# A change to a kernel

A Trainium2 kernel in raw Bass. Each change is traced through the code before it is run; then its result is given, and at the end why.

## The inputs

From the reference program:

~~~python
D_MODEL = 1024
BATCH = 1
SEQ = 1024
DEPTH = 1
DEC_BATCH = 8
DEC_SEQ = 1
PAST_LEN = 2048
PAGE_SIZE = 128
HEAD_DIM = 64
GLA_HEADS = 4
GLA_LOWRANK = 16
GLA_TAU = 16.0
GLA_CHUNK = 64
NSA_HEADS = 8
NSA_KV_HEADS = 2
NSA_GROUP = NSA_HEADS // NSA_KV_HEADS
CMP_BLOCK = 32
CMP_STRIDE = 16
CMP_HIDDEN = 64
SEL_BLOCK = 64
SEL_RATIO = SEL_BLOCK // CMP_STRIDE
SEL_TOPK = 16
WINDOW = 512
NSA_QBLOCK = 128
FORCE_SCORE = 1.0e4
MLSTM_HEADS = 4
MLSTM_CHUNK = 64
CONV_WIDTH = 4
D_FF = 4 * D_MODEL
EPS = 1e-6
GLA_W = GLA_HEADS * HEAD_DIM
NSA_W = NSA_HEADS * HEAD_DIM
KV_W = NSA_KV_HEADS * HEAD_DIM
MLSTM_W = MLSTM_HEADS * HEAD_DIM
MIX_W = GLA_W + NSA_W + MLSTM_W
IN_SPLITS = (GLA_W, GLA_W, GLA_W, GLA_W, GLA_LOWRANK,
             NSA_W, KV_W, KV_W, KV_W, KV_W, KV_W, KV_W, 3 * NSA_HEADS,
             MLSTM_W, MLSTM_W, MLSTM_HEADS, MLSTM_HEADS, MLSTM_W)
IN_W = sum(IN_SPLITS)
kernel_name = 'hybrid_gla_nsa_mlstm_step'
~~~

The reference program's inputs, by name, type and shape:

~~~text
x_prompt: float32 [1, 1024, 1024]
x_sample: float32 [8, 1, 1024]
cache_nsa_kv: float32 [1, 160, 128, 4, 2, 64]
cache_nsa_win: float32 [1, 8, 512, 2, 2, 64]
state_gla: float32 [1, 8, 4, 64, 64]
state_mlstm_c: float32 [1, 8, 4, 64, 64]
state_mlstm_n: float32 [1, 8, 4, 64]
state_mlstm_m: float32 [1, 8, 4]
state_mlstm_conv: float32 [1, 8, 3, 256]
page_table: int32 [8, 16]
norm1_g: float32 [1, 1024]
w_in: float32 [1, 1024, 3120]
gla_a_w: float32 [1, 16, 256]
gla_a_b: float32 [1, 256]
gla_norm_g: float32 [1, 64]
nsa_qk_g: float32 [1, 4, 64]
nsa_gate_b: float32 [1, 24]
cmp_pe: float32 [1, 2, 32, 64]
cmp_w1: float32 [1, 2, 32, 64, 64]
cmp_b1: float32 [1, 2, 64]
cmp_w2: float32 [1, 2, 64, 64]
cmp_b2: float32 [1, 2, 64]
ml_conv_w: float32 [1, 4, 256]
ml_conv_b: float32 [1, 256]
ml_wq: float32 [1, 4, 64, 64]
ml_wk: float32 [1, 4, 64, 64]
ml_gate_b: float32 [1, 2, 4]
ml_norm_g: float32 [1, 64]
ml_skip: float32 [1, 256]
w_out: float32 [1, 1024, 1024]
norm2_g: float32 [1, 1024]
w_up: float32 [1, 1024, 4096]
w_down: float32 [1, 4096, 1024]
~~~

## The kernel

This version passes the check below. Parts that the changes do not touch are left out, as marked.

~~~python
import concourse.bass as bass
from concourse import mybir
from contextlib import ExitStack
F32 = mybir.dt.float32
F32R = mybir.dt.float32r
U32 = mybir.dt.uint32
I32 = mybir.dt.int32
ACT = mybir.ActivationFunctionType
ALU = mybir.AluOpType
AX = mybir.AxisListType
ds = bass.ds
P = 128
D = 1024
T = 1024
NS = 8
TT = T + NS
# ... lines 17 to 33 left out
    def sem(name):
        held.append(nc.alloc_semaphore(f"{stage}_{name}"))
        return held[-1]
# ... lines 37 to 42 left out
        last = nc.tensor.matmul(out, wL, mH, start=False, stop=(k == n - 1))
# ... lines 44 to 48 left out
NCH = T // CH
NB = T // 16 - 1
# ... lines 51 to 57 left out
def project_and_prepare(nc, io, keep):
    x_p = io["x_prompt"].rearrange("b t d -> (b t) d")
    x_s = io["x_sample"].rearrange("b t d -> (b t) d")
    w_in = io["w_in"].rearrange("l d n -> (l d) n").rearrange("(k p) n -> p k n", p=P)
    xTd = io["xT"].rearrange("(k p) t -> p k t", p=P)
    zT, zS = io["zT"], io["zS"]
    ident, ones, eps, hold = keep["ident"], keep["ones"], keep["eps"], keep["hold"]
# ... lines 65 to 73 left out
    with ExitStack() as ctx:
        sb = lambda n, s, d=F32: ctx.enter_context(nc.sbuf_tensor(n, s, d))
        sem = semaphores(nc, ctx, "project")
# ... lines 77 to 87 left out
        gbias, ngb, b1 = sb("gbias", [4, 2]), sb("ngb", [P, 1])[32:56, :], sb("b1", [64, 2])
        peT = sb("peT", [P, 64])
        hi, hid, sg = (sb(n, [64, 2, 2, 64]) for n in ("hi", "hid", "sg"))
        ksq, krt = sb("ksq", [64, 2, 64]), sb("krt", [64, 2, 64])
        A, B, C, V, E = (hold[:, at:at + n] for at, n in ((HOLD_A, 6912), (HOLD_B, 2080), (HOLD_C, 2048), (HOLD_D, 4096), (HOLD_E, 4128)))
# ... lines 93 to 106 left out
        w1 = V[:, :].rearrange("p (s a r b e) -> p s a r b e", s=2, a=2, r=8, b=2)
        Z = [ctx.enter_context(nc.psum_tensor(f"pz{i}", [P, 512], F32)) for i in range(3)]
        L = [ctx.enter_context(nc.psum_tensor(f"pl{i}", [P, 512], F32)) for i in range(3)]
# ... lines 110 to 123 left out
        cb_done, cb_ready, hid_done, hi_copied, hid_ready, act_sig, act_ready = (
            sem(n) for n in ("cb_done", "cb_ready", "hid_done", "hi_copied", "hid_ready", "act_sig", "act_ready"))
# ... lines 126 to 132 left out
        with nc.Block() as block:
            @block.gpsimd
            def _(pool):
                nc.gpsimd.memset(ident[:, :], 0.0).then_inc(const_ready, 1)
                nc.gpsimd.memset(ones[:, :], 1.0)
                nc.gpsimd.memset(eps[:, :], EPS).then_inc(const_ready, 1)
# ... lines 139 to 162 left out
            def _(sp):
                def load_weights(s):
                    sp.wait_ge(wL_ready, s)
                    sp.dma_start(raw[:, :, :], w_in[:, :, COLUMNS[s]:COLUMNS[s] + P]).then_inc(raw_in, 16)
# ... lines 167 to 177 left out
                for at, n, to in GATES:
                    sp.dma_start(raw[:, :, to:to + n], w_in[:, :, at:at + n]).then_inc(raw_in, 16)
# ... lines 180 to 194 left out
                sp.dma_start(gbias[:, :], io["ml_gate_b"].rearrange("l k h -> h (l k)")).then_inc(small_in, 16)
# ... lines 196 to 238 left out
                sp.dma_start(io["w1S"][:, :], V[:, :]).then_inc(out_done, 16)
# ... lines 240 to 280 left out
            def _(pe):
# ... lines 282 to 426 left out
                pe.wait_ge(hid_ready, 1)
# ... lines 428 to 442 left out
                nc.tensor.matmul(L[2][0:64, 0:2 * NB], w2[:, 0, :], hid[:, 0, :, 0:NB], start=True, stop=True).then_inc(kc_done, 1)
# ... lines 444 to 510 left out
            def _(act):
# ... lines 512 to 529 left out
                def high_rows(t):
# ... lines 531 to 534 left out
                    nc.scalar.activation(rstd[:, t * P:t * P + n], SUM[:, 0:n], ACT.Sqrt,
                                         scale=1.0 / D, bias=eps[:, :]).then_inc(rms_ready, 1)
# ... lines 537 to 582 left out
                def roots(n):
                    for third in range(NT):
                        act.wait_ge(ssq_done, 3 * n + third + 1)
                        nc.scalar.activation(qt[:, n % 2, cols[third]], L[third][:, 0:TC], ACT.Sqrt,
                                             scale=1.0 / HD, bias=eps[:, :]).then_inc(rt_ready, 1)
# ... lines 588 to 629 left out
                nc.scalar.activation(R[64:68, :], fc, ACT.Exp).then_inc(rows_ready, 1)
                nc.scalar.activation(R[96:100, :], mm[:, 1:1 + T], ACT.Exp, scale=-1.0).then_inc(rows_ready, 1)
# ... lines 632 to 647 left out
                for slot in range(2):
                    act.wait_ge(hid_ready, slot + 1)
# ... lines 650 to 656 left out
                kv = L[2][0:64, 0:2 * NB].rearrange("p (h n) -> p h n", h=2)
                nc.scalar.activation(kcmp[:, :, 0:NB], kv, ACT.Identity, bias=b2[:, 0:1]).then_inc(kc_copied, 1)
                nc.scalar.activation(ksq[:, :, 0:NB], kv, ACT.Square, bias=b2[:, 0:1]).then_inc(kc_copied, 1)
# ... lines 660 to 663 left out
                nc.scalar.activation(krt[:, :, 0:NB], L[1][0:64, 0:2 * NB].rearrange("p (h n) -> p h n", h=2), ACT.Sqrt,
                                     scale=1.0 / HD, bias=eps[0:64, :]).then_inc(krt_ready, 1)
# ... lines 666 to 715 left out
            def _(dve):
# ... lines 717 to 799 left out
                def hidden_sum(slot):
# ... lines 801 to 803 left out
                    last.then_inc(hid_ready, 1)
# ... lines 805 to 956 left out
FULL, WIN, CMP = 1, 2, 0
# ... lines 958 to 971 left out
        self.freed, self.bank = [], []
        last_user = [-1] * 4
        ring = 0
        for u, (i, kv, heads) in enumerate(self.units):
# ... lines 976 to 998 left out
        self.by_act = [sum(1 for g in range(n) if g % 2 == 0) for n in range(len(self.groups) + 1)]
# ... lines 1000 to 1017 left out
def load_decode(sp, io, at, loaded):
    q2, ksn, kwn, v_new, gates, gbias, pages = (at[k] for k in ("q2", "ksn", "kwn", "v_new", "gates", "gbias", "pages"))
    for p in range(NPAGE):
        sp.dma_start(pages[p * 8:p * 8 + 8, :], io["page_table"][:, p:p + 1].rearrange("s a -> a s").broadcast_to([8, NS])).then_inc(loaded, 16)
    for h in range(2):
        rows = slice(h * 64, h * 64 + 64)
        sp.dma_start(q2[rows, :, :], io["qkT"][h * 256:h * 256 + 256, T:TT].rearrange("(g d) s -> d g s", d=64)).then_inc(loaded, 16)
# ... lines 1025 to 1030 left out
    for s in range(NS):
        sp.dma_start(gates[8 * s:8 * s + 8, :], io["zS"][s, NG:NG + 24].rearrange("(r b) -> r b", b=3)).then_inc(loaded, 16)
        sp.dma_start(gbias[8 * s:8 * s + 8, :], io["nsa_gate_b"][0, :].rearrange("(r b) -> r b", b=3)).then_inc(loaded, 16)
def attend_prompt(nc, io, keep, at_dec):
# ... lines 1035 to 1037 left out
    with ExitStack() as ctx:
        sb = lambda n, s, d=F32: ctx.enter_context(nc.sbuf_tensor(n, s, d))
        sem = semaphores(nc, ctx, "attend")
# ... lines 1041 to 1057 left out
        S = ctx.enter_context(nc.psum_tensor("pS", [P, 4 * 512], F32))
# ... lines 1059 to 1069 left out
        def tile_of(u):
            i, kv, heads = sched.units[u]
            return 2 * i + kv
        def weights_at(u, h, branch, c=0):
            i, kv, heads = sched.units[u]
            return ((h - heads[0]) * (TILES(i, FULL) + TILES(i, WIN)) + (0 if branch == FULL else TILES(i, FULL)) + c) * P
        with nc.Block() as block:
            @block.gpsimd
            def _(pool):
# ... lines 1079 to 1106 left out
                def scale_sliding(s):
                    u, branch, heads = sched.steps[s]
                    i, kv, _ = sched.units[u]
# ... lines 1110 to 1127 left out
            def _(sp):
# ... lines 1129 to 1132 left out
                keys = io["qkT"][4 * P:6 * P, 0:T].rearrange("(n d) t -> d n t", d=64)
                for part, cols in enumerate((slice(0, 2 * P), slice(2 * P, T))):
                    for at in (0, 64):
                        sp.dma_start(kraw[at:at + 64, :, cols], keys[:, :, cols]).then_inc(k_in[part], 16)
# ... lines 1137 to 1146 left out
            def _(pe):
                pe.wait_ge(masks_r, 1)
                pe.wait_ge(c_split, 1)
                def score(s):
                    u, branch, heads = sched.steps[s]
                    i, kv, _ = sched.units[u]
# ... lines 1153 to 1173 left out
                    keys = kv if branch == FULL else kv + 2
# ... lines 1175 to 1197 left out
                def turn(n):
                    u, kind, pair = sched.groups[n]
                    i, kv, heads = sched.units[u]
# ... lines 1201 to 1207 left out
                    if n >= 2:
                        by_act, by_dve = sched.copied(n - 1)
                        pe.wait_ge(copied_a if n % 2 == 0 else copied_v, by_act if n % 2 == 0 else by_dve)
# ... lines 1211 to 1222 left out
                def weigh(n):
                    u, kind, pair = sched.groups[n]
                    i, kv, heads = sched.units[u]
                    by_act, by_dve = sched.copied(n + 1)
                    pe.wait_ge(copied_a if n % 2 == 0 else copied_v, by_act if n % 2 == 0 else by_dve)
# ... lines 1228 to 1265 left out
            def _(act):
# ... lines 1267 to 1284 left out
                def exponentials(s):
                    u, branch, heads = sched.steps[s]
                    i, kv, _ = sched.units[u]
                    act.wait_ge(nm_ready, s + 1)
                    bank = S[:, sched.bank[s] * 512:]
                    if branch == CMP:
# ... lines 1291 to 1293 left out
                        for h in range(4):
                            last = nc.scalar.activation(pc[t % 2][:, h, :], bank[:, h * P:(h + 1) * P], ACT.Exp, bias=nm[:, s % 4, h:h + 1],
# ... lines 1296 to 1301 left out
                    for k, h in enumerate(heads):
                        at = weights_at(u, h, branch)
                        last = nc.scalar.activation(pm[:, u % 2, at:at + w], bank[:, k * w:(k + 1) * w], ACT.Exp, bias=nm[:, s % 4, k:k + 1],
# ... lines 1305 to 1313 left out
                def copy_out(t):
                    i, kv = t // 2, t % 2
# ... lines 1316 to 1320 left out
                    nc.scalar.activation(oT[:, kv * 2:kv * 2 + 2, i * P:(i + 1) * P],
# ... lines 1322 to 1345 left out
            def _(dve):
# ... lines 1347 to 1349 left out
                def low_first_keys():
                    cols = slice(0, 2 * P)
# ... lines 1352 to 1362 left out
                def row_max(s):
                    u, branch, heads = sched.steps[s]
                    i, kv, _ = sched.units[u]
# ... lines 1366 to 1375 left out
                def scale_head(s):
                    u, branch, heads = sched.steps[s]
                    i, kv, _ = sched.units[u]
                    dve.wait_ge(p_ready, s + 1)
                    if branch == CMP:
# ... lines 1381 to 1385 left out
                        for h in range(4):
                            gate = (kv * 4 + h) * 3 + CMP
# ... lines 1388 to 1391 left out
                    own = slice(heads[0], heads[-1] + 1)
# ... lines 1393 to 1395 left out
                    for h in heads:
                        at, gate = weights_at(u, h, FULL), (kv * 4 + h) * 3 + FULL
# ... lines 1398 to 1438 left out
L = 2048
# ... lines 1440 to 1444 left out
def gla_and_gather(nc, io, keep, at):
    ident, vnat, decay, onat = (keep[k] for k in ("ident", "v_nat", "decay", "onat"))
    q2, gbias, qbd, q64, gates, rows_of, of_rows, idx, sTa, hid, G = (
        at[k] for k in ("q2", "gbias", "qbd", "q64", "gates", "rows_of", "of_rows", "idx", "sTa", "hid", "G"))
    zT = io["zT"]
    cache = io["cache_nsa_kv"].rearrange("l n (g r) k h d -> (l n g) (r k h d)", r=8)
    with ExitStack() as ctx:
        sb = lambda n, s, d=F32: ctx.enter_context(nc.sbuf_tensor(n, s, d))
        sem = semaphores(nc, ctx, "gla")
        spare = keep["rows_nat"][:, :, :].rearrange("p i c -> p (i c)")
        dd = [spare[:, n * HP * 9 * P:(n + 1) * HP * 9 * P].rearrange("p (k l t) -> p k l t", k=HP, l=9) for n in range(2)]
        kd = [spare[:, 2 * HP * 9 * P:2 * HP * 9 * P + HP * 8 * P].rearrange("p (k l t) -> p k l t", k=HP, l=8), sb("kd1", [P, HP, 8, P])]
        zq = sb("zq", [P, 2, 4, P])
        eb = sb("eb", [P, 2, HP])
# ... lines 1459 to 1465 stand in the diff
        tr = keep["hs"][:, :, :, :].rearrange("p i h e -> p (i h e)")[:, 0:4 * 512].rearrange("p (a b) -> p a b", a=4)
        sc = ctx.enter_context(nc.psum_tensor("prs", [P, 1024], F32))
        ps = [ctx.enter_context(nc.psum_tensor(f"pr{i}", [P, 512], F32)) for i in range(6)]
# ... lines 1469 to 1488 stand in the diff
            sem("kt_done"), sem("kt_copied"), sem("og_done"), sem("og_copied"), sem("dl_done"), sem("g_updated"))
        with nc.Block() as block:
            @block.sync
            def _(sp):
# ... lines 1493 to 1502 stand in the diff
                        load_z(s + 1)
                    for half in range(2):
                        sp.wait_ge(gathered[half], 16 * (s + 1))
                        sp.dma_start(io["vS"][s, :, half * 8:half * 8 + 8, :].rearrange("p r (h d) -> p r h d", h=2),
                                     kv[half][:, :, 3, :, :]).then_inc(v_stored[half], 16)
# ... lines 1508 to 1510 left out
            def _(pool):
                def gather(s, half):
                    if s:
                        pool.wait_ge(f_done, NFILL * (s - 1) + 6 * half + 6)
                        pool.wait_ge(v_stored[half], 16 * s)
                    nc.gpsimd.indirect_dma_start(out=rows[:, half, :], out_offset=None, in_=cache,
                                                 in_offset=bass.IndirectOffsetOnAxis(ap=idx[:, half, s:s + 1].bitcast(U32), axis=0)
                                                 ).then_inc(gathered[half], 16)
                def keys(c):
                    pool.wait_ge(factors, c + 1)
                    pool.wait_ge(z_in[c % 2], 16 * (c // 2 + 1))
                    if c >= 2:
                        pool.wait_ge(og_done, c - 1)
                    nc.gpsimd.tensor_tensor(kd[c % 2][:, :, :, :], zq[:, c % 2, 2:4, :].unsqueeze(2).broadcast_to([P, HP, 8, P]),
                                            dd[c % 2][:, :, 0:8, :], ALU.mult).then_inc(keyed, 1)
                gather(0, 0)
                gather(0, 1)
                nc.gpsimd.memset(qbd[:, :, :], 0.0)
                nc.gpsimd.memset(rows_of[:, :], 1.0)
                nc.gpsimd.memset(of_rows[:, :], 1.0)
# ... lines 1531 to 1536 stand in the diff
                nc.gpsimd.affine_select(out=of_rows[:, :], in_=of_rows[:, :], compare_op=ALU.is_ge, fill=0.0,
                                        base=0, pattern=[[1, NR]], channel_multiplier=-4)
                nc.gpsimd.affine_select(out=lvl[:, 7, :].bitcast(I32), in_=lvl[:, 7, :].bitcast(I32), compare_op=ALU.is_equal, fill=0,
                                        base=0, pattern=[[1, P]], channel_multiplier=-1)
# ... lines 1541 to 1544 left out
                last.then_inc(masked, 1)
                pool.wait_ge(masked, 1)
                nc.gpsimd.affine_select(out=rows_of[:, :], in_=rows_of[:, :], compare_op=ALU.is_ge, fill=0.0,
                                        base=3, pattern=[[4, 16]], channel_multiplier=-1)
                nc.gpsimd.affine_select(out=of_rows[:, :], in_=of_rows[:, :], compare_op=ALU.is_ge, fill=0.0,
                                        base=3, pattern=[[-1, NR]], channel_multiplier=4)
                for l in range(NL):
# ... lines 1552 to 1554 left out
                    last = nc.gpsimd.affine_select(out=v, in_=v, compare_op=ALU.is_gt, fill=0,
                                                   base=half, pattern=[[2 * half, nb], [0, half]], channel_multiplier=-1)
                last.then_inc(masked, 1)
                pool.wait_ge(masked, 2)
                for l in range(NL):
                    half = 1 << l
                    v = lvl[:, l, :].bitcast(I32).rearrange("p (b h c) -> p b h c", h=2, c=half)[:, :, 1, :]
                    nb = P // (2 * half)
# ... lines 1563 to 1573 stand in the diff
                    half, f = n // 6, n % 6
                    if f == 0:
                        pe.wait_ge(gathered[half], 16 * (s + 1))
                    if NFILL * s + n >= 2:
# ... lines 1578 to 1614 stand in the diff
                        pe.wait_ge(sc_used, 8 * c + l)
                    for hp in range(HP):
                        for side in range(2):
                            rws = slice(side * 64, side * 64 + 64)
                            k, q = ((zq[rws, c % 2, 2 + hp, :], zq[rws, c % 2, hp, :]) if l == NL else
                                    (kd[c % 2][rws, hp, l, :], dd[c % 2][rws, hp, l, :]))
                            last = nc.tensor.matmul(side_sc[:, side, hp, :], k, q, start=True, stop=True)
                    last.then_inc(sc_done, 1)
# ... lines 1623 to 1629 left out
                def keys_by_values(c):
                    pe.wait_ge(kt_copied, c + 1)
                    for hp in range(HP):
                        last = nc.tensor.matmul(dl[:, hp * P:(hp + 1) * P], kn[:, hp, :], vnat[:, c, hp * P:(hp + 1) * P],
                                                start=True, stop=True)
# ... lines 1635 to 1640 stand in the diff
                    for h in range(4):
                        nc.tensor.matmul(og[:, h * 64:(h + 1) * 64], pT[:, h % 2, h // 2, :], vnat[:, c, h * 64:(h + 1) * 64], start=(h == 0), stop=False)
                    for hp in range(HP):
# ... lines 1644 to 1660 stand in the diff
                        if n == 5:
# ... lines 1662 to 1671 stand in the diff
                    if done >= 4:
# ... lines 1673 to 1682 stand in the diff
                def decays(c):
                    nc.scalar.drain()
                    nc.scalar.activation(dd[c % 2][:, :, :, :], dd[c % 2][:, :, :, :], ACT.Exp, scale=-1.0 / 16.0).then_inc(factors, 1)
                sizes(0)
                decays(0)
                for it in range(NCH + 1):
                    for n in range(NFILL if it < NCH else 6):
# ... lines 1690 to 1696 stand in the diff
                        if n == 6:
                            act.wait_ge(kt_done, it + 1)
                            nc.scalar.activation(kn[:, :, :], kt[:, 0:2 * P].rearrange("p (k c) -> p k c", k=2), ACT.Copy).then_inc(kt_copied, 1)
                        if n == 8 and it + 1 < NCH:
# ... lines 1701 to 1706 stand in the diff
                    b = decay[:, :, c * P:(c + 1) * P]
                    for l in levels:
                        if l < NL:
                            half = 1 << l
                            nb = P // (2 * half)
                            blocks = b.rearrange("p k (b w) -> p k b w", w=2 * half)
                            last = nc.vector.tensor_tensor(dd[c % 2][:, :, l, :].rearrange("p k (b w) -> p k b w", w=2 * half), blocks,
                                                           blocks[:, :, :, half - 1:half].broadcast_to([P, HP, nb, 2 * half]), ALU.subtract)
                        elif l == KEND:
                            last = nc.vector.tensor_tensor(dd[c % 2][:, :, KEND, :], b, b[:, :, P - 1:P].broadcast_to([P, HP, P]), ALU.subtract)
                        else:
                            last = nc.vector.tensor_copy(dd[c % 2][:, :, QIN, :], b)
                    return last
                def queries(c):
                    q = zq[:, c % 2, 0:2, :]
                    dve.wait_ge(z_in[c % 2], 16 * (c // 2 + 1))
                    nc.vector.tensor_scalar(q, q, HD ** -0.5, None, ALU.mult)
                    dve.wait_ge(factors, c + 1)
                    nc.vector.tensor_copy(eb[:, c % 2, :].unsqueeze(2), dd[c % 2][:, :, QIN, P - 1:P])
                    nc.vector.drain()
                    dve.wait_ge(keyed, c + 1)
                    nc.vector.tensor_tensor(dd[c % 2][:, :, QIN, :], q, dd[c % 2][:, :, QIN, :], ALU.mult)
                    nc.vector.tensor_tensor(dd[c % 2][:, :, 0:NL, :], q.unsqueeze(2).broadcast_to([P, HP, NL, P]), dd[c % 2][:, :, 0:NL, :],
                                            ALU.mult).then_inc(queried, 1)
                def merge(c, l):
                    nc.vector.drain()
                    if l == 0 and c:
                        dve.wait_ge(og_done, c)
                    if l == 0 and c == 0:
                        dve.wait_ge(setup, 1)
                    dve.wait_ge(sc_done, 8 * c + l + 1)
                    nc.vector.tensor_copy(carry[0:1, 0:1], eb[0:1, 0, 0:1])
                    nc.vector.copy_predicated(pT[:, :, :, :], lvl[:, l, :].unsqueeze(1).unsqueeze(1).broadcast_to([P, 2, HP, P]),
                                              side_sc).then_inc(sc_used, 1)
                def update(c):
                    dve.wait_ge(og_done, c + 1)
                    dve.wait_ge(dl_done, c + 1)
                    for h in range(4):
                        rws = slice((h % 2) * 64, (h % 2) * 64 + 64)
                        last = nc.vector.scalar_tensor_tensor(out=G[rws, h // 2, rws], in0=G[rws, h // 2, rws],
                                                              scalar=eb[rws, c % 2, h // 2:h // 2 + 1], in1=dl[rws, h * 64:h * 64 + 64],
                                                              op0=ALU.mult, op1=ALU.add)
                    last.then_inc(g_updated, 1)
                def copy_fill(s, n):
                    done = NFILL * s + n
                    dve.wait_ge(f_done, done + 1)
                    if done >= 4:
                        dve.wait_ge(f_used, done - 3)
                    nc.vector.tensor_copy(tr[:, n % 4, :], TP[n % 2][:, :]).then_inc(copied_v, 1)
                def add_hidden(s):
                    dve.wait_ge(hid_copied, s + 1)
                    for h in range(2):
# ... lines 1759 to 1792 stand in the diff
    hold = keep["hold"]
    wide = lambda n: hold[:, STEP_AT + n * HP * NS * 65:STEP_AT + (n + 1) * HP * NS * 65].rearrange("p (k s e) -> p k s e", k=HP, s=NS)
    return {
        "vb": wide(0), "vm": wide(1), "Cs": wide(2), "Gs": wide(3)[:, :, :, 0:64],
# ... lines 1797 to 1804 left out
def load_steps(sp, io, at, loads):
# ... lines 1806 to 1811 left out
    for h in range(4):
        rws, hp = slice((h % 2) * 64, (h % 2) * 64 + 64), h // 2
# ... lines 1814 to 1825 left out
def constants_of_steps(nc, pool, keep, at, laid):
# ... lines 1827 to 1839 left out
    nc.gpsimd.affine_select(out=own4[:, :, :], in_=own4[:, :, :], compare_op=ALU.is_ge, fill=0.0,
                            base=0, pattern=[[-32, 4], [-4, 8]], channel_multiplier=1)
    for j in range(4):
        nc.gpsimd.tensor_copy(qp[:, :, :].rearrange("p (a j) c -> p a j c", j=4)[:, :, j, j * 8:j * 8 + 8],
                              at["qbd"][:, :, :].rearrange("p (a j) c -> p a j c", j=4)[:, :, j, :])
    for h in range(2):
        nc.gpsimd.drain()
        rws = slice(h * 64, h * 64 + 64)
# ... lines 1848 to 1852 left out
        last = nc.gpsimd.tensor_copy(b2k[rws, :], b2[:, 0:1])
    last.then_inc(laid, 1)
    pool.wait_ge(laid, 2)
    nc.gpsimd.affine_select(out=own4[:, :, :], in_=own4[:, :, :], compare_op=ALU.is_ge, fill=0.0,
# ... lines 1857 to 1861 left out
def mlstm_prompt(nc, io, keep, at):
    ident, vnat, mqk, mknat, R, RN, hs = (keep[k] for k in ("ident", "v_nat", "mqk", "mk_nat", "rows", "rows_cols", "hs"))
    with ExitStack() as ctx:
        sb = lambda n, s, d=F32: ctx.enter_context(nc.sbuf_tensor(n, s, d))
        sem = semaphores(nc, ctx, "mlstm")
# ... lines 1867 to 1880 left out
        setup, masks_r, wc_done, wc_ready, pw_done, w_ready, st_done, p_ready, kw_ready = (
            sem(n) for n in ("setup", "masks_r", "wc_done", "wc_ready", "pw_done", "w_ready", "st_done", "p_ready", "kw_ready"))
        pa_done, pd_done, num_done, c_updated, h_ready, step_in, laid, v_ready, gates_high, gates_ready = (
            sem(n) for n in ("pa_done", "pd_done", "num_done", "c_updated", "h_ready", "step_in", "laid", "v_ready", "gates_high", "gates_ready"))
        with nc.Block() as block:
            @block.sync
            def _(sp):
                load_steps(sp, io, at, step_in)
                for h in range(4):
                    rws, cols = slice((h % 2) * 64, (h % 2) * 64 + 64), slice((h % 2) * 64, (h % 2) * 64 + 64)
# ... lines 1891 to 1893 left out
            def _(pool):
# ... lines 1895 to 1898 left out
                nc.gpsimd.affine_select(out=sel127[:, :], in_=sel127[:, :], compare_op=ALU.not_equal, fill=1.0,
                                        base=-(P - 1), pattern=[[0, P]], channel_multiplier=1).then_inc(setup, 1)
                nc.gpsimd.affine_select(out=spread, in_=spread, compare_op=ALU.not_equal, fill=1.0,
                                        base=0, pattern=[[-1, 4], [0, P]], channel_multiplier=1)
                nc.gpsimd.drain()
                nc.gpsimd.affine_select(out=spread, in_=spread, compare_op=ALU.not_equal, fill=1.0,
                                        base=-32, pattern=[[-1, 4], [0, P]], channel_multiplier=1).then_inc(setup, 1)
                nc.gpsimd.affine_select(out=maskT, in_=maskT, compare_op=ALU.is_ge, fill=-BIG,
                                        base=0, pattern=[[0, 4], [1, P]], channel_multiplier=-1).then_inc(setup, 1)
                constants_of_steps(nc, pool, keep, at, laid)
            @block.tensor
            def _(pe):
                pe.wait_ge(setup, 1)
# ... lines 1912 to 1914 left out
                def scores(c):
# ... lines 1916 to 1924 left out
                    for hp in range(HP):
                        for side in range(2):
                            rws = slice(side * 64, side * 64 + 64)
# ... lines 1928 to 1954 left out
            def _(act):
                nc.scalar.activation(gates_r[:, :], R[0:64, :], ACT.Copy).then_inc(gates_high, 1)
                nc.scalar.activation(ident_r[:, :], ident[:, :], ACT.Copy)
                act.wait_ge(setup, 2)
                nc.scalar.activation(spread_r[:, :, :], spread, ACT.Copy)
                act.wait_ge(setup, 3)
# ... lines 1961 to 1964 left out
                for c in range(NCH):
# ... lines 1966 to 1968 left out
                    for h in range(4):
                        last = nc.scalar.activation(wT[:, c % 2, h, :], pw[c % 2][:, h * P:(h + 1) * P], ACT.Exp, bias=RN[:, c, 4 + h:5 + h])
# ... lines 1971 to 2011 left out
def decode_steps(nc, io, keep, at):
    ident, eps, ones, mixS, mqd, dcd = (keep[k] for k in ("ident", "eps", "ones", "mixS", "mqk_dec", "decay_dec"))
    onat, hs, RN, uact = (keep[k] for k in ("onat", "hs", "rows_cols", "uact"))
    gated = keep["hold"][:, GATE_AT:GATE_AT + HP * TT]
    vb, Gs, vm, Cs, qk, m0, gi, gf, gb, blk = (at[n] for n in ("vb", "Gs", "vm", "Cs", "qk", "m0", "gi", "gf", "gb", "blk"))
    win, qp, own8, pick64, oN, q64, kwn, v_new, gates, rows_of, of_rows = (
        at[n] for n in ("win", "qp", "own8", "pick64", "oN", "q64", "kwn", "v_new", "gates", "rows_of", "of_rows"))
    with ExitStack() as ctx:
        sb = lambda n, s, d=F32: ctx.enter_context(nc.sbuf_tensor(n, s, d))
        sem = semaphores(nc, ctx, "step")
        kv = sb("kvd", [P, HP, NS, 65])
        lf, wc, wl, em = (sb(n, [P, HP, NS]) for n in ("lf", "wcd", "wld", "emd"))
        mt, C, stored = at["mt"], at["C"], at["sample_out"]
        qbd, qbm = sb("qbd", [P, HP, NS, 2]), sb("qbm", [P, HP, NS, 2])
# ... lines 2026 to 2028 left out
        S = sb("Sw", [NR, WIN_ROWS])
# ... lines 2030 to 2039 left out
        zeroed, kt_done, copied_v, copied_a, sc_done, new_done, mx_ready, p_ready, pt_done, pt_copied, av_done, reduced, nat_done = (
# ... lines 2041 to 2047 left out
        with nc.Block() as block:
            @block.gpsimd
            def _(pool):
                nc.gpsimd.memset(qbd[:, :, :, :], 0.0)
                nc.gpsimd.memset(qbm[:, :, :, :], 0.0)
                nc.gpsimd.memset(S[:, :], 0.0).then_inc(zeroed, 1)
# ... lines 2054 to 2057 left out
                nc.gpsimd.tensor_tensor(gated, at["gr"], at["sigr"], ALU.mult).then_inc(gated_done, 1)
# ... lines 2059 to 2061 left out
            def _(sp):
# ... lines 2063 to 2069 left out
                sp.dma_start(io["grS"][:, :], gated).then_inc(stored, 16)
# ... lines 2071 to 2140 left out
            def _(act):
                nc.scalar.activation(dcd[:, :, :], dcd[:, :, :], ACT.Exp, scale=1.0 / 16.0).then_inc(G_FACT, 1)
# ... lines 2143 to 2165 left out
                act.wait_ge(zeroed, 1)
                act.wait_ge(mx_ready, 1)
                nc.scalar.activation(S[:, 1:WIN_ROWS], SC[0:NR, 1:WIN_ROWS], ACT.Exp, bias=mx[:, :], accum_out=den[:, :])
                nc.scalar.activation(en[:, :], sn[:, :], ACT.Exp, bias=mx[:, :]).then_inc(p_ready, 1)
# ... lines 2170 to 2173 left out
                nc.scalar.activation(sqo[:, :, :, :], heads(RG, 1), ACT.Sqrt, scale=1.0 / HD, bias=eps[0:64, :]).then_inc(G_RT, 1)
# ... lines 2175 to 2178 left out
                nc.scalar.activation(sqo[:, :, :, :], heads(RM, 2), ACT.Sqrt, scale=1.0 / HD, bias=eps[0:64, :]).then_inc(M_RT, 1)
                act.wait_ge(ssh_ready, 1)
                nc.scalar.activation(ssh[:, :], ssh[:, :], ACT.Sqrt, scale=1.0 / HD, bias=eps[:, :]).then_inc(rth_ready, 1)
            @block.vector
            def _(dve):
# ... lines 2184 to 2195 left out
                dve.wait_ge(zeroed, 1)
# ... lines 2197 to 2204 left out
                nc.vector.tensor_tensor(Gs, Gs, kv[:, :, :, 0:64], ALU.add).then_inc(G_STATE, 1)
# ... lines 2206 to 2282 left out
def decode_tail(nc, io, keep, at):
    ident, eps, ones, g4, b2, mixS = (keep[k] for k in ("ident", "eps", "ones", "g4", "b2", "mixS"))
    qp, ip, own8, pick64, oN, w2d, cb, b2k = (at[n] for n in ("qp", "ip", "own8", "pick64", "oN", "w2d", "cb", "b2k"))
    q64, gates, rows_of, of_rows, ksn, v_new, sTa, hid = (
        at[k] for k in ("q64", "gates", "rows_of", "of_rows", "ksn", "v_new", "sTa", "hid"))
    with ExitStack() as ctx:
        sb = lambda n, s, d=F32: ctx.enter_context(nc.sbuf_tensor(n, s, d))
        prompt_out, sample_out, first_in, gains_in = (at[n] for n in ("prompt_out", "sample_out", "first_in", "gains_in"))
        sem = semaphores(nc, ctx, "blocks", (prompt_out, sample_out, first_in, gains_in))
# ... lines 2292 to 2302 left out
        S = scratch[0:NR, 6 * NS * P:6 * NS * P + L]
# ... lines 2304 to 2309 left out
        earlier = sb("earlier", [16, 30, 30])
# ... lines 2311 to 2316 left out
        warm = sb("warm", [1, 2])
# ... lines 2318 to 2327 left out
        with nc.Block() as block:
# ... lines 2329 to 2435 left out
            def _(act):
# ... lines 2437 to 2439 left out
                for j in range(2):
                    nc.scalar.activation(sg[:, j, :, :], hid[:, j, :, :], ACT.Sigmoid, bias=cb[:, j:j + 1]).then_inc(sg_ready, 1)
# ... lines 2442 to 2449 left out
                nc.scalar.activation(rt[:, 0:NBD], CB[0:NR, P:P + NBD], ACT.Sqrt, scale=1.0 / HD, bias=eps[0:NR, :]).then_inc(rt_ready, 1)
                nc.scalar.activation(warm[:, 1:2], eps[0:1, :], ACT.Exp)
                act.wait_ge(c_max, 1)
                nc.scalar.activation(pc[:, 0:NBD], pc[:, 0:NBD], ACT.Exp, bias=mc[:, :], accum_out=dc[:, :]).then_inc(c_exp, 1)
# ... lines 2454 to 2460 left out
                for b in range(4):
                    act.wait_ge(s_pen, b + 1)
                    at_b = slice(b * 512, (b + 1) * 512)
                    nc.scalar.activation(S[:, at_b], S[:, at_b], ACT.Exp, bias=mx[:, :], accum_out=den4[:, b:b + 1]).then_inc(s_exp, 1)
                nc.scalar.activation(en[:, :], sn[:, :], ACT.Exp, bias=mx[:, :]).then_inc(en_ready, 1)
                act.wait_ge(ssh_ready, 1)
                nc.scalar.activation(ssh[:, :], ssh[:, :], ACT.Sqrt, scale=1.0 / HD, bias=eps[:, :]).then_inc(rth_ready, 1)
# ... lines 2468 to 2595 left out
def mix_and_mixer(nc, io, keep, hH, hL):
    ident, eps, ones, uact, onat, nsaT, hs, mixS, pool_flat = (
        keep[k] for k in ("ident", "eps", "ones", "uact", "onat", "nsaT", "hs", "mixS", "onat_flat"))
# ... lines 2599 to 2604 left out
    with ExitStack() as ctx:
        sb = lambda n, s, d=F32: ctx.enter_context(nc.sbuf_tensor(n, s, d))
        sem = semaphores(nc, ctx, "mixer")
# ... lines 2608 to 2647 left out
        with nc.Block() as block:
# ... lines 2649 to 2795 left out
            def _(act):
# ... lines 2797 to 2823 left out
                def root(third):
                    act.wait_ge(sum_done, third + 1)
                    nc.scalar.activation(rn[:, cols[third]], SUM[third][:, 0:TC], ACT.Sqrt, scale=1.0 / D, bias=eps[:, :]).then_inc(rt_done, 1)
# ... lines 2827 to 3050 left out
        sb = lambda n, s, d=F32: ctx.enter_context(nc.sbuf_tensor(n, s, d))
        keep = {"ident": sb("ident", [P, P]), "eps": sb("eps", [P, 1]), "ones": sb("ones", [P, P])}
# ... lines 3053 to 3105 left out
    arrays, io = {}, {}
# ... lines 3107 to 3109 left out
        io[name] = nc.dram_tensor(f"in_{name}_dram", a.shape, _mybir.dt.from_np(a.dtype), kind="ExternalInput").ap()
# ... lines 3111 to 3117 left out
~~~

## The check

Each version is built for the chip and then run in the instruction-level simulator with its race detector on. The run must end, and the outputs must be finite and agree with the reference within bounds. A version can fail by a data race, a semaphore race, a deadlock, NaN or inf, wrong values, a read of memory that it has not written, or a refusal by the build. The simulator fills memory that was never written with NaN and refuses most reads of bytes that still belong to an earlier tile. The race detector takes semaphore waits and drains, with what follows from them, as order. Queue order serves between TensorE's matmuls and transposes, except in the row-tile case below; on another engine it does not order a compute instruction's write after an earlier compute instruction's read, whatever the distance. It also counts as data races, when nothing orders them, two engines on one PSUM bank and 32-partition quadrant, reads included; two matmuls from different row tiles of one tiling mode into one bank and quadrant; and two Pool instructions in which different Q7 cores both read or both write the same 16 partitions, the cores being counted from each operand's start partition. A wait on an engine's compute instruction covers its earlier compute instructions. Most reads of SBUF or PSUM bytes last written under another tensor's name are refused, padding included.

## Change 1, to the kernel above

~~~diff
--- before.py
+++ after.py
@@ -1459,7 +1459,7 @@
         lvl = sb("lvl", [P, 8, P], U32)
         pT = sb("pTg", [P, 2, HP, P])
         kn = sb("kn", [P, HP, P])
-        carry = sb("carry", [1, 1])
+        carry, warm = sb("carry", [1, 1]), sb("warm_exp", [1, 1])
         rows = sb("page_rows", [P, 2, 8 * 512])
         kv = [rows[:, half, :].rearrange("p (r k h d) -> p r k h d", r=8, k=4, h=2) for half in range(2)]
         w1 = sb("w1_heads", [P, 2, 16, 2, 64])
@@ -1469,20 +1469,23 @@
         TP, HIDP, og, kt = ps[0:2], ps[2:4], ps[4], ps[5]
         side_sc = sc[:, :].rearrange("p (b x) -> p b x", b=2)[:, :, 0:2 * P].rearrange("p b (k t) -> p b k t", k=2)
         HID = [HIDP[h][:, 0:2 * P].rearrange("p (j g) -> p j g", j=2) for h in range(2)]
-        SCP = HIDP[0][:, 2 * P:3 * P]
+        ORDER = ((2, 2, 0, 0, 1, 1), (0, 0, 1, 1, 2, 2))
+        SCP = [og[:, (2 + n) * P:(3 + n) * P] for n in range(2)]
         dl = kt[:, 256:512]
         NFILL = 12
         by_act = (0, 2, 4, 5, 6, 7, 8, 10)
         by_dve = (1, 3, 9, 11)
+        first_level = lambda c: 6 if c < NCH - 1 else 4
         def copies(s, n):
             own = by_act if n in by_act else by_dve
             return len(own) * s + own.index(n) + 1
-        zeroed, gated, setup, masked = sem("zeroed"), sem("gated"), sem("setup"), sem("masked")
+        zeroed, gated, q_laid, setup, masked = sem("zeroed"), sem("gated"), sem("q_laid"), sem("setup"), sem("masked")
         z_in, w_in, gathered, v_stored = (
-            [sem(f"z_in{i}") for i in range(2)], sem("w_in"), [sem(f"gathered{i}") for i in range(2)],
+            [sem(f"z_in{i}") for i in range(2)], [sem(f"w_in{i}") for i in range(2)], [sem(f"gathered{i}") for i in range(2)],
             [sem(f"v_stored{i}") for i in range(2)])
         f_done, copied_a, copied_v, f_used, hid_copied, hid_ready = (
             sem("f_done"), sem("copied_a"), sem("copied_v"), sem("f_used"), sem("hid_copied"), sem("hid_ready"))
+        sc_kept = sem("sc_kept")
         diffs, factors, keyed, queried, sc_done, sc_used = (
             sem("diffs"), sem("factors"), sem("keyed"), sem("queried"), sem("sc_done"), sem("sc_used"))
         kt_done, kt_copied, og_done, og_copied, dl_done, g_updated = (
@@ -1493,10 +1496,16 @@
                 def load_z(c):
                     sp.dma_start(zq[:, c % 2, :, :], zT[GQ:GQ + 4 * P, c * P:(c + 1) * P].rearrange("(j p) t -> p j t", p=P)
                                  ).then_inc(z_in[c % 2], 16)
+                def load_w1(half):
+                    at = slice(half * 8, half * 8 + 8)
+                    for j in range(2):
+                        sp.dma_start(w1[:, j, at, :, :],
+                                     io["w1S"].rearrange("p (j r w e) -> p j r w e", j=2, r=16, w=2)[:, j, at, :, :]).then_inc(w_in[half], 16)
                 load_z(0)
+                load_w1(0)
                 load_z(1)
                 sp.wait_ge(gathered[0], 16)
-                sp.dma_start(w1[:, :, :, :, :].rearrange("p j r w e -> p (j r w e)"), io["w1S"][:, :]).then_inc(w_in, 16)
+                load_w1(1)
                 for s in range(NS):
                     if 1 <= s < NCH - 1:
                         sp.wait_ge(og_done, s)
@@ -1531,6 +1540,7 @@
                 nc.gpsimd.memset(G[:, :, :], 0.0)
                 nc.gpsimd.memset(pT[:, :, :, :], 0.0)
                 nc.gpsimd.memset(lvl[:, :, :].bitcast(I32), 1).then_inc(zeroed, 1)
+                keys(0)
                 pool.wait_ge(zeroed, 1)
                 nc.gpsimd.affine_select(out=rows_of[:, :], in_=rows_of[:, :], compare_op=ALU.is_ge, fill=0.0,
                                         base=0, pattern=[[-4, 16]], channel_multiplier=1)
@@ -1563,11 +1573,10 @@
                     last = nc.gpsimd.affine_select(out=v, in_=v, compare_op=ALU.is_ge, fill=0,
                                                    base=0, pattern=[[-2 * half, nb], [0, half]], channel_multiplier=1)
                 last.then_inc(setup, 1)
-                keys(0)
                 for c in range(NCH - 1):
                     gather(c + 1, 0)
+                    gather(c + 1, 1)
                     keys(c + 1)
-                    gather(c + 1, 1)
             @block.tensor
             def _(pe):
                 def fill(s, n):
@@ -1578,37 +1587,35 @@
                         prior = (s, n - 2) if n >= 2 else (s - 1, n + NFILL - 2)
                         pe.wait_ge(copied_a if prior[1] in by_act else copied_v, copies(*prior))
                     for u in range(4):
-                        token = kv[half][:, (f % 2) * 4 + u, f // 2, :, :].rearrange("p h d -> p (h d)")
+                        token = kv[half][:, (f % 2) * 4 + u, ORDER[half][f], :, :].rearrange("p h d -> p (h d)")
                         last = nc.tensor.transpose(TP[n % 2][:, u * P:(u + 1) * P], token, ident[:, :])
                     last.then_inc(f_done, 1)
                 def use(s, n):
                     half, f = n // 6, n % 6
                     pe.wait_ge(copied_a if n in by_act else copied_v, copies(s, n))
-                    if f < 4:
-                        j = f // 2
-                        if n == 0:
-                            pe.wait_ge(w_in, 16)
-                            if s:
-                                pe.wait_ge(hid_ready, s)
+                    j = ORDER[half][f]
+                    if j < 2:
+                        if n in (2, 6):
+                            pe.wait_ge(w_in[half], 32)
+                        if n == 2 and s:
+                            pe.wait_ge(hid_ready, s)
                         for u in range(4):
                             r = half * 8 + (f % 2) * 4 + u
                             for h in range(2):
                                 rws = slice(h * 64, h * 64 + 64)
                                 last = nc.tensor.matmul(HID[h][:, j, :], w1[rws, j, r, :, :].rearrange("d w e -> d (w e)"),
                                                         tr[rws, n % 4, u * P:(u + 1) * P],
-                                                        start=(j == 0 and r == 0), stop=(h == 1 and j == 1 and r == 15))
+                                                        start=(j == 0 and r == 0), stop=(j == 1 and r == 15))
                     else:
-                        if n == 4:
-                            pe.wait_ge(gated, 1)
+                        if n == 0:
+                            pe.wait_ge(q_laid, 1)
                         for u in range(4):
-                            r = half * 8 + (f - 4) * 4 + u
-                            last = nc.tensor.matmul(SCP[:, r * 8:r * 8 + 8], tr[:, n % 4, u * P:(u + 1) * P], qbd[:, s, :],
-                                                    start=False, stop=r == 15)
+                            r = half * 8 + (f % 2) * 4 + u
+                            last = nc.tensor.matmul(SCP[s % 2][:, r * 8:r * 8 + 8], tr[:, n % 4, u * P:(u + 1) * P], qbd[:, s, :],
+                                                    start=True, stop=True)
                     last.then_inc(f_used, 1)
                 def level(c, l):
                     if l == 0:
-                        if c == 0:
-                            pe.wait_ge(setup, 1)
                         pe.wait_ge(keyed, c + 1)
                         pe.wait_ge(queried, c + 1)
                     if 8 * c + l:
@@ -1635,6 +1642,7 @@
                     last.then_inc(dl_done, 1)
                 def outputs(c):
                     pe.wait_ge(sc_used, 8 * c + 8)
+                    pe.wait_ge(sc_kept, c + 1)
                     if c:
                         pe.wait_ge(og_copied, c)
                         pe.wait_ge(g_updated, c)
@@ -1644,17 +1652,16 @@
                         last = nc.tensor.matmul(og[:, hp * P:(hp + 1) * P], dd[c % 2][:, hp, QIN, :], G[:, hp, :],
                                                 start=False, stop=hp == HP - 1)
                     last.then_inc(og_done, 1)
-                for it in range(NCH + 1):
-                    for n in range(NFILL if it < NCH else 4):
-                        if it < NCH:
-                            fill(it, n)
+                for it in range(NCH):
+                    for n in range(NFILL):
+                        fill(it, n)
                         if n < 2 and it:
                             level(it - 1, n + 6)
-                        if n >= 6 and it < NCH:
-                            level(it, n - 6)
-                        if n and it < NCH:
+                        if first_level(it) <= n < first_level(it) + 8:
+                            level(it, n - first_level(it))
+                        if n:
                             use(it, n - 1)
-                        elif n == 0 and it:
+                        elif it:
                             use(it - 1, NFILL - 1)
                         if n == 3 and it:
                             outputs(it - 1)
@@ -1662,10 +1669,13 @@
                             turn_keys(it)
                         if n == 8:
                             keys_by_values(it)
+                use(NCH - 1, NFILL - 1)
+                outputs(NCH - 1)
             @block.scalar
             def _(act):
                 act.wait_ge(gated, 1)
                 nc.scalar.activation(gates[:, :], gates[:, :], ACT.Sigmoid)
+                nc.scalar.activation(warm[:, :], keep["eps"][0:1, :], ACT.Exp)
                 def copy_fill(s, n):
                     done = NFILL * s + n
                     act.wait_ge(f_done, done + 1)
@@ -1673,10 +1683,13 @@
                         act.wait_ge(f_used, done - 3)
                     nc.scalar.activation(tr[:, n % 4, :], TP[n % 2][:, :], ACT.Copy).then_inc(copied_a, 1)
                 def copy_hidden(s):
+                    act.wait_ge(f_used, NFILL * s + 10)
+                    for h in range(2):
+                        last = nc.scalar.activation(hid[h * 64:h * 64 + 64, :, s, :], HID[h][0:64, :, :], ACT.Copy)
+                    last.then_inc(hid_copied, 1)
+                def copy_scores(s):
                     act.wait_ge(f_used, NFILL * (s + 1))
-                    for h in range(2):
-                        nc.scalar.activation(hid[h * 64:h * 64 + 64, :, s, :], HID[h][0:64, :, :], ACT.Copy)
-                    nc.scalar.activation(sTa[:, :, s * 8:s * 8 + 8], SCP.rearrange("p (r c) -> p r c", r=16), ACT.Copy).then_inc(hid_copied, 1)
+                    nc.scalar.activation(sTa[:, :, s * 8:s * 8 + 8], SCP[s % 2].rearrange("p (r c) -> p r c", r=16), ACT.Copy).then_inc(sc_kept, 1)
                 def sizes(c):
                     act.wait_ge(diffs, c + 1)
                     nc.scalar.activation(dd[c % 2][:, :, :, :], dd[c % 2][:, :, :, :], ACT.Abs)
@@ -1690,7 +1703,7 @@
                         if n in by_act and it < NCH:
                             copy_fill(it, n)
                         if n == 0 and it:
-                            copy_hidden(it - 1)
+                            copy_scores(it - 1)
                         if n == 4 and it:
                             act.wait_ge(og_done, it)
                             nc.scalar.activation(onat[:, it - 1, 0:256], og[:, 0:256], ACT.Copy).then_inc(og_copied, 1)
@@ -1701,6 +1714,8 @@
                             sizes(it + 1)
                         if n == 10 and it + 1 < NCH:
                             decays(it + 1)
+                        if n == 11:
+                            copy_hidden(it)
             @block.vector
             def _(dve):
                 def differences(c, levels):
@@ -1759,34 +1774,36 @@
                         own = hid[h * 64:h * 64 + 64, :, s, 0:NBD]
                         last = nc.vector.tensor_tensor(own, HID[h][64:P, :, 1:P], own, ALU.add)
                     last.then_inc(hid_ready, 1)
+                nc.vector.tensor_tensor(gates[:, :], gates[:, :], gbias[:, :], ALU.add).then_inc(gated, 1)
                 differences(0, range(9)).then_inc(diffs, 1)
                 dve.wait_ge(zeroed, 1)
                 for h in range(2):
                     rws = slice(h * 64, h * 64 + 64)
-                    nc.vector.tensor_copy(qbd[rws, :, h * 4:h * 4 + 4], q2[rws, :, :].rearrange("p g s -> p s g"))
+                    last = nc.vector.tensor_copy(qbd[rws, :, h * 4:h * 4 + 4], q2[rws, :, :].rearrange("p g s -> p s g"))
                     nc.vector.tensor_copy(q64[:, :].rearrange("p (s h g) -> p s h g", h=2, g=4)[:, :, h, :],
                                           q2[rws, :, :].rearrange("p g s -> p s g"))
-                nc.vector.tensor_tensor(gates[:, :], gates[:, :], gbias[:, :], ALU.add).then_inc(gated, 1)
-                for it in range(NCH + 1):
-                    for n in range(NFILL if it < NCH else 5):
-                        if n in by_dve and it < NCH:
+                last.then_inc(q_laid, 1)
+                for it in range(NCH):
+                    for n in range(NFILL):
+                        if n in by_dve:
                             copy_fill(it, n)
-                        if n == 1 and it:
-                            add_hidden(it - 1)
                         if n < 2 and it:
                             merge(it - 1, n + 6)
-                        if n == 4:
-                            if it:
-                                update(it - 1)
-                            if it < NCH:
-                                nc.vector.drain()
-                                queries(it)
-                        if n == 5 and it + 1 < NCH:
-                            differences(it + 1, range(0, 4))
-                        if n == 6 and it + 1 < NCH:
-                            differences(it + 1, range(4, 9)).then_inc(diffs, 1)
-                        if n >= 6:
-                            merge(it, n - 6)
+                        if n == 0 and it:
+                            add_hidden(it - 1)
+                        if n == 2:
+                            nc.vector.drain()
+                            queries(it)
+                        if n == 4 and it:
+                            update(it - 1)
+                        if first_level(it) <= n < first_level(it) + 8:
+                            merge(it, n - first_level(it))
+                        if it + 1 < NCH and n in (5, 6, 7):
+                            last = differences(it + 1, (range(0, 4), range(4, 6), range(6, 9))[n - 5])
+                            if n == 7:
+                                last.then_inc(diffs, 1)
+                add_hidden(NCH - 1)
+                update(NCH - 1)
 STEP_AT = 2112
 GATE_AT = 16512
 def place_steps(sb, keep):
~~~

### Trace

1. Hunks in order.
- `warm` [1,1] is new.
- `ORDER` permutes the slots. `SCP` moves from bank `HIDP[0]` to two halves of `og`, columns 256:384 and 384:512. `first_level` is 6, or 4 for c=7. `q_laid`, `w_in[0..1]` and `sc_kept` are new semaphores.
- SP: `w1` is loaded in four DMAs, two per `w_in[half]`.
- Pool: `keys(0)` moves ahead of the mask work, and both gathers precede `keys(c+1)`.
- PE: `fill` and `use` follow `ORDER`. Score matmuls become `start=True, stop=True` into `SCP[s%2]`. The `setup` wait leaves `level`, `outputs` gains an `sc_kept` wait, and the trip it=8 becomes a tail.
- ACT: warm Exp, `copy_hidden` at n=11, `copy_scores` at n=0.
- DVE: the gates add comes first, `q_laid` is raised, and `add_hidden`, `queries` and `differences` are retimed.

2. Numbers. NCH=NS=8, NFILL=12. Uses 0, 1, 10 and 11 have j=2 (scores, bank `og`). Uses 2 to 9 write HID. `use(s,m)` raises `f_used` to 12s+m+1 and is issued at n=m+1. On PE, trip it: `use(it-1,11)` at n=0, `use(it,0)` at n=1, `use(it,1)` at n=2, `outputs(it-1)` then `use(it,2)`'s neighbour at n=3, `use(it,10)` at n=11.

3. `w_in`. Each half gets two DMAs, +32, and the wait is `wait_ge(w_in[half], 32)`, the full count. Use 2 (r=0..3) is the first reader of half 0 and use 6 (r=8..11) the first of half 1. Both carry the wait. `io["w1S"]` was stored in an earlier stage, as before.

4. Accumulation in HID. Use 2 has j=0, f=2, r=0, so `start` is set on the first matmul of each bank. The order is j0 r0..7, j1 r0..7, j0 r8..15, j1 r8..15. The Trainium skill, "PSUM — Partial Sum Buffer", states that a start clears the bits of the whole bank, and that a later matmul overwrites where the bit is clear and adds where it is set. So j1 r0 overwrites and the rest add. The sums are right.

5. Accumulation in `og`. The score starts clear the bits of bank `og`, but the `outputs` group is issued contiguously with `start=(h == 0)`, and no score matmul falls inside it. That start leaves data alone, so `SCP[it%2]` columns 0:64, written by uses 0 and 1, survive until `copy_scores`. Values hold.

6. Can `copy_scores(s)` on ACT overlap a PE write to bank `og`? The same skill page warns that two engines on one bank and quadrant collide even at disjoint columns. Both accesses span 128 partitions.
- `copy_scores(0)` is issued at it=1, n=0, after `copy_fill(1,0)`. It waits `f_used>=12`.
- The next PE write into `og` is `use(1,0)`, into `SCP[1]`. Its only waits are `copied_a >= copies(1,0)` = 9 and `q_laid>=1`.
- `copied_a`=9 comes from `copy_fill(1,0)`, which precedes `copy_scores(0)` on ACT, so it does not cover the score read.
- Earlier PE waits at n=1: `fill(1,1)` waits `copied_v` for (0,11), value 4. That DVE copy waits `f_done` 12 and `f_used` 8, neither behind `sc_kept`.
- `level(0,7)` waits `sc_used>=7`, from `merge(0,6)` at DVE it=1, n=0. That merge precedes `add_hidden(0)` and waits only `sc_done`.
- `level(0,6)` at n=0 waits `sc_used>=6`, which is earlier still.
- `sc_kept` is waited on only in `outputs(0)`, at n=3, after `use(1,0)` and `use(1,1)`.

No chain orders the ACT read of `og[:,256:384]` against the PE write of `og[:,384:416]`. The two `SCP` halves lie in one 2 KiB bank, so the double buffer does not separate them. This is a bank conflict on trip 1. It repeats for s=1..6: at it=4, `copy_scores(3)` reads `SCP[1]` while `use(4,0)` writes `SCP[0]`. At it=8 no further use follows, and `outputs(7)` waits `sc_kept>=8`.

7. The `onat` copy of `og[:,0:256]` at ACT n=4 waits `og_done>=it`. The next PE write to the bank is `use(it,10)`, which waits `copied_a` for (it,10), later on ACT than the `onat` copy. That pair is ordered. In the other direction, uses 0 and 1 precede `outputs`, so `og_done` covers them.

8. HID readers. `copy_hidden(s)` waits `f_used>=12s+10`, which is use 9, the last HID write. `add_hidden(s)` waits `hid_copied>=s+1`, and `use(s+1,2)` waits `hid_ready>=s+1`. With `SCP` gone from `HIDP[0]`, uses 10, 11, 0 and 1 stay off those banks. The chain ACT, DVE, PE is complete. The trip it=8 has `range(6)`, so n=11 does not occur and `copy_hidden(8)` is never issued.

9. `keys(0)` moved before `pool.wait_ge(zeroed, 1)`: does it close a cycle? It waits `factors>=1`. That needs `gated` (first DVE statement) and `diffs` (second), both before `dve.wait_ge(zeroed, 1)`. `zeroed` was already raised by the memset ahead of `keys(0)`. No cycle forms. The `setup` wait dropped from `level` guarded nothing it reads, since `lvl` is read in `merge`, which waits `setup` at c=0, l=0.

10. `q_laid`. `last` is the h=1 `qbd` copy, and a wait on it covers the h=0 copy. Both follow the `zeroed` wait. `use(0,0)` therefore reads a finished `qbd`.

11. Gathers. `gather(1,1)` waits `f_done>=12`, and `keys(1)` now follows it. `level(1,0)` comes at PE it=1, n=6, well after `fill(0,11)`, and nothing in trip 0 needs `keyed`=2. `fill(0,11)` needs `copied_v` for (0,9), which follows `merge(0,2)`, fed by `level(0,2)` at PE n=8. This runs forward.

12. `differences(it+1)` at n=5 rewrites `dd[(it+1)%2]`, last read by `outputs(it-1)`. `update(it-1)` at n=4 waits `og_done>=it` first, which orders it. `queries(it)` at n=2 waits `factors>=it+1`, raised at ACT n=10 of the previous trip, and `keyed>=it+1`, which needs `og_done>=it-1`, also earlier. `sizes(it+1)` at ACT n=8 waits `diffs` from DVE n=7, after `merge(it,1)`, which needs `level(it,1)` at PE n=7. That level does not depend on ACT n=8.

13. Last trip. `first_level(7)`=4 gives levels 0..7 at n=4..11 on both PE and DVE. `merge(7,0)` waits `og_done>=7`, from `outputs(6)` at n=3. `sc_used` reaches 64 for `outputs(7)`, and `g_updated`=7 comes at DVE n=4. The counts meet.

14. `warm` is written only, from `eps[0:1,:]`, set in an earlier stage. It is [1,1] fp32 SBUF, legal for ACT, and overlaps neither the Sigmoid on `gates` nor `sizes(0)`. PSUM use is unchanged at eight banks.

15. Weighing. Semaphore counts, accumulation flags and liveness close. The fault of step 6 stands in printed lines: the ACT read in `copy_scores(0)` and the PE write in `use(1,0)` share bank `og` and all four quadrants with no wait between them, on every schedule. It is met at the start of trip 1, before any later fault could show. The forecast is a data race by PSUM bank conflict.

Verdict before the run: it fails with a data race (chance of passing: 6 in 100).

### Result

The version failed with a data race.

~~~text
PsumBankConflict: PSUM bank conflict (core 0): Activation READ(pr4) and the earlier PE WRITE(pr4) both use PSUM bank 6, partitions 0-31, and nothing orders them: the earlier instruction is PE instruction #4133 and engine Activation is only synchronized with PE instructions through #4124.
Prior Instruction I-8489 :  PE Matmult wait:S[gla_q_laid]>=1 out=[dt.float32@pr4_set+384:[[512, 128], [1, 8]]] in=[dt.float32@qbd_n_set+8:[[64, 128], [1, 8]], dt.float32@hs_set:[[2080, 128], [1, 128]]] start_tensor_calc=True stop_tensor_calc=True tile_size=(128, 128) tile_position=(0, 0) 
Current Instruction I-10047 : ACT Activation wait:S[gla_f_used]>=12 out=[dt.float32@sTa_set:[[1024, 128], [64, 16], [1, 8]]] in=[dt.float32@pr4_set+256:[[512, 128], [1, 128]], 0, 1, 0] func=ActivationFunctionType.Copy  update:S[gla_sc_kept]++1
~~~

## Trying a fix

Step 6 found this: PE #4133 (I-8489), writing `pr4_set+384`, is the first matmul of `use(1, 0)`; ACT I-10047, reading `pr4_set+256`, is `copy_scores(0)`. One repair is to hold every trip's use 0 until `sc_kept` counts the previous score copy.

~~~diff
--- before.py
+++ after.py
@@ -1610,4 +1610,6 @@
                         if n == 0:
                             pe.wait_ge(q_laid, 1)
+                            if s:
+                                pe.wait_ge(sc_kept, s)
                         for u in range(4):
                             r = half * 8 + (f % 2) * 4 + u
~~~

`use(s, 0)` now waits for `copy_scores(s - 1)`, which needs only `fill(s, 0)` and `use(s - 1, 11)`, both earlier on PE, so no cycle forms. Uses 10 and 11 already follow the `onat` copy. The remaining risk is `update`, now after `queries`: if the left-out `turn_keys` leaned on `queried`, bank `pr5` would conflict next. A direct `g_updated` wait there is likelier. Chance of passing: 82 in 100.

The patched version passed the check.

The run shows no race or deadlock left; it was not a chip run. The patch cures the fault, giving up overlap of the score copy with `use(s, 0)`. An `SCP` half in another bank would be another place, untried. "Every trip's use 0" is false of trip 0, which `if s` skips. "Needs only" omits ACT's earlier `sizes(s)`, which waits for DVE's `diffs`. The forecast guessed at the left-out `turn_keys`; no `pr5` conflict appeared.

## Why change 1 failed

The deciding rule comes from the Trainium skill, "PSUM — Partial Sum Buffer": two engines on one bank and quadrant collide even at disjoint columns. Before the change `SCP` lay in `HIDP[0]`, and `use` at n=0 waited `hid_ready>=s`, which followed the score copy through `hid_copied`. A run on the chip would be harmed: where the two overlap, that page reports `PSUM_COLLISION`, status 1004, and mostly wrong read data.

The trace in hindsight. Step 6 decided it, and it holds. One slip: step 2, "`outputs(it-1)` then `use(it,2)`'s neighbour at n=3", has the order wrong; at n=3 PE issues `use(it,2)` first and `outputs(it-1)` after it. `use(it,2)` writes HID and not `og`, so nothing rests on the slip. Steps 3 and 14 rested partly on left-out lines, for the order of the stage that stores `io["w1S"]` and sets `eps` against this one. The failing run stopped at trip 1. The patched version ran all the trips, and what steps 11, 12 and 13 expect of the later ones met no fault there; the repeats that step 6 gives for s=1..6 were never run without the added wait.

To carry over. When a PSUM result is double-buffered by column slices, check whether both slices lie in one bank and share a 32-partition quadrant; if so, a matmul into either slice and an ACT or DVE read of the other must be ordered, by a direct wait or through a chain of waits.
